# A change to a kernel

A Trainium2 kernel in raw Bass. Each change is traced through the code before it is run; then its result is given, and at the end why.

## The inputs

From the reference program:

~~~python
D_MODEL = 1024
BATCH = 1
SEQ = 128
DEPTH = 1
DEC_BATCH = 1
DEC_SEQ = 512
PAST_LEN = 128
GRID_W = 64
HEAD_DIM = 64
N_Q_HEADS = 8
N_KV_HEADS = 2
GQA_GROUP = N_Q_HEADS // N_KV_HEADS
D_ATTN = N_Q_HEADS * HEAD_DIM
D_KV = N_KV_HEADS * HEAD_DIM
RWKV_HEAD = 64
N_RWKV_HEADS = 8
D_RWKV = N_RWKV_HEADS * RWKV_HEAD
DECAY_LORA = 32
AAA_LORA = 32
GATE_LORA = 96
D_RWKV_IN = 3 * D_RWKV + 2 * DECAY_LORA + 2 * AAA_LORA + GATE_LORA
D_IN = D_ATTN + 2 * D_KV + D_RWKV_IN
D_MIX = D_ATTN + D_RWKV
RWKV_SPLITS = [D_RWKV, 2 * D_RWKV, 3 * D_RWKV, 3 * D_RWKV + 2 * DECAY_LORA, 3 * D_RWKV + 2 * DECAY_LORA + 2 * AAA_LORA]
N_GROUPS = 4
EXPERTS_PER_GROUP = 4
N_EXPERTS = N_GROUPS * EXPERTS_PER_GROUP
TOP_K_FINE = 2
D_EXPERT = 512
Q_BLOCK = 128
ROPE_THETA = 10000.0
NORM_EPS = 1e-6
GN_EPS = 64e-5
DECAY_SCALE = 0.6065306597
kernel_name = 'hymba_gqa_rwkv7_hmoe_diffusion_step'
~~~

The reference program's inputs, by name, type and shape:

~~~text
x_prompt: float32 [1, 128, 1024]
x_sample: float32 [1, 512, 1024]
cache_k: float32 [1, 1, 128, 2, 64]
cache_v: float32 [1, 1, 128, 2, 64]
state_rwkv: float32 [1, 1, 2, 8, 64, 64]
c: float32 [1, 1024]
c_ctx: float32 [1024]
w_mod: float32 [1, 1024, 6144]
b_mod: float32 [1, 6144]
norm1_g: float32 [1, 1024]
norm2_g: float32 [1, 1024]
w_in: float32 [1, 1024, 2528]
mu_shift: float32 [1, 2, 1760]
q_norm_g: float32 [1, 64]
k_norm_g: float32 [1, 64]
w0: float32 [1, 2, 512]
w_lora_up: float32 [1, 2, 32, 512]
a0: float32 [1, 2, 512]
a_lora_up: float32 [1, 2, 32, 512]
g_lora_up: float32 [1, 96, 512]
k_k: float32 [1, 512]
k_a: float32 [1, 512]
r_k: float32 [1, 8, 64]
ln_x_g: float32 [1, 512]
ln_x_b: float32 [1, 512]
w_out: float32 [1, 1024, 1024]
router_c: float32 [1, 1024, 4]
router_c_b: float32 [1, 4]
router_f: float32 [1, 1024, 16]
router_f_b: float32 [1, 16]
exp_gate: float32 [1, 16, 1024, 512]
exp_up: float32 [1, 16, 1024, 512]
exp_down: float32 [1, 16, 512, 1024]
~~~

## The kernel

This version passes the check below. Parts that the changes do not touch are left out, as marked.

~~~python
from contextlib import ExitStack
import numpy as np
import concourse.bass as bass
from concourse import mybir
F32 = mybir.dt.float32
I32 = mybir.dt.int32
ACT = mybir.ActivationFunctionType
ALU = mybir.AluOpType
AX = mybir.AxisListType
P = 128
D = 1024
KT = D // P
T_CTX, T_LAT = 128, 512
T = T_CTX + T_LAT
NTT = T // P
# ... lines 16 to 22 left out
NC4 = D_RWKV // P
# ... lines 24 to 29 left out
NG, EPG, NE = 4, 4, 16
# ... lines 31 to 43 left out
_CONST = {}
def _const_cols():
    at = 0
    for name, n in (("ident", P), ("sel", 2 * P), ("istack", C), ("upto", 2 * P), ("blockones", P),
                    ("spare", P), ("eye32", 32), ("eye16", 256),
                    ("rope_c", 4 * HD), ("rope_s", 4 * HD), ("nsel", 40), ("bsel", NTT * P),
                    ("ones", P), ("stricttri", P), ("prio", 4), ("tile_iota", NE), ("expert_row", NE),
                    ("tie", NE), ("rank_of", NE), ("cap_rows", NE), ("out_row", NE), ("gain_rows", 1)):
        _CONST[name] = (at, n)
        at += n
    _CONST["mask_s"] = (at, 8 * C)
    _CONST["row_iota"] = (at + 8 * C, P)
# ... lines 56 to 58 left out
def const_table():
    out = np.zeros((P, NCONST + 8 * C + P), np.float32)
    def put(name, value):
        a, n = _CONST[name]
        out[:, a:a + n] = np.asarray(value, np.float32).reshape(P, n)
    q = np.arange(P)
    half, pos = q // C, q % C
    put("ident", np.eye(P))
    put("istack", pos[:, None] == np.arange(C)[None])
    put("ones", np.ones((P, P)))
# ... lines 69 to 81 left out
    put("eye32", (q % 32)[:, None] == np.arange(32)[None])
# ... lines 83 to 118 left out
def build(nc, x_prompt, x_sample, cache_k, cache_v, state_rwkv, c, c_ctx, w_mod, b_mod, norm1_g, norm2_g, w_in,
# ... lines 120 to 123 left out
    with ctx:
# ... lines 125 to 131 left out
        ps = ctx.enter_context(nc.psum_tensor("ps", [P, 8, 512], F32))
        def view(at, *shape):
            n = int(np.prod(shape))
            assert at + n <= 53000, (at, n)
            v = arena[:, at:at + n]
            if len(shape) == 1:
                return v
            names = "abcdef"[:len(shape)]
            return v.rearrange("p (%s) -> p %s" % (" ".join(names), " ".join(names)), **dict(zip(names, shape)))
# ... lines 141 to 145 left out
        def cst(name, *shape):
            a, n = _CONST[name]
# ... lines 148 to 152 left out
        ident, istack, ones, blockones = cst("ident"), cst("istack"), cst("ones"), cst("blockones")
        stricttri = cst("stricttri")
        eye32 = cst("eye32")
        mask_s = view(_CONST["bsel"][0], 2, 2, 2 * C)
# ... lines 157 to 170 left out
        router = take(KT, NG + NE)
        rbias = take(NG + NE)
# ... lines 173 to 176 left out
        COND_AT = top[0]
        cond32 = take(KT, 35)
# ... lines 179 to 190 left out
        xg_d = nc.dram_tensor("gathered_tokens", (SPARE_ROW + P, D), F32, kind="Internal").ap()
        yg_d = nc.dram_tensor("expert_outputs", (NR * P, D), F32, kind="Internal").ap()
        mod_d = nc.dram_tensor("mod_scratch", (2, 4 * D), F32, kind="Internal").ap()
        MIX_SUMS_END = R + 4 * T + T + PAST + 8 * NC4 * T + 2 * NTT * D_RWKV + 24 * P + T + 120
        at = R
        xs = view(at, NTT, D); at += NTT * D
        shift1 = view(at, 2, D); gain1 = view(at + 2 * D, 2, D); at += 4 * D
        ring = view(at, 3, KT, 512); at += 3 * KT * 512
        hT = view(at, KT, T); at += KT * T
        htmp = view(at, 2, D); at += 2 * D
        raw = view(at, 2, T + 4); at += 2 * (T + 4)
        cond = view(at, 2, 2, KT); at += 4 * KT
# ... lines 203 to 225 left out
        def chunk_of(what):
            kind, j = what
            if kind in ("mod", "mod2"):
                at_j = 512 * (ORDER_MOD[j] if kind == "mod" else MOD1 + j)
                return w_mod[0][:, at_j:at_j + 512].rearrange("(p k) n -> p k n", k=KT), 512
# ... lines 231 to 253 left out
        g1bc = view(CB + NET * T + 2048, D)
        at = max(at, MIX_SUMS_END)
# ... lines 256 to 260 left out
        ksq = view(R + NTT * D + 640, NC4, T)
# ... lines 262 to 266 left out
        qn = view(R + NTT * D, NTT, 640)
        sq = qn
        hss, hrs = view(R + NTT * D + 3200, NTT, 10), view(R + NTT * D + 3250, NTT, 10)
        sq_ok, hss_ok, hstd_ok, qn_ok, kc_out, tq_mm, tq_ok = (sem(n) for n in (
            "sq_ok", "hss_ok", "hstd_ok", "qn_ok", "kc_out", "tq_mm", "tq_ok"))
        assert at <= 53000, at
# ... lines 273 to 278 left out
        small = [
# ... lines 280 to 286 left out
            (router[:, :, 0:NG], router_c[0].rearrange("(k p) n -> p k n", p=P)),
            (router[:, :, NG:], router_f[0].rearrange("(k p) n -> p k n", p=P)),
            (rbias[:, 0:NG], router_c_b[0].partition_broadcast(P)),
            (rbias[:, NG:], router_f_b[0].partition_broadcast(P)),
# ... lines 291 to 305 left out
        with nc.Block() as block:
            @block.sync
            def _(sp):
# ... lines 309 to 334 left out
                for g in range(2):
                    sp.wait_ge(row_ok, g + 1)
                    for cc in range(2):
                        sp.dma_start(mod_d[cc, 2048 * g:2048 * (g + 1)].rearrange("(j n) -> j n", n=512),
                                     mrow2[4 * cc:4 * cc + 4, g, :]).then_inc(st_row[g], 16)
# ... lines 340 to 342 left out
            def _(pool):
# ... lines 344 to 354 left out
                for g in range(2):
                    for cc in range(2):
                        pool.dma_start(brow2[4 * cc:4 * cc + 4, g, :], b_mod[0, 2048 * (1 + g):2048 * (2 + g)].rearrange(
# ... lines 358 to 361 left out
                for cc in range(2):
                    pool.dma_start(g2row[4 * cc:4 * cc + 2, :], norm2_g[0].rearrange("(j n) -> j n", n=512)).then_inc(ld_g2, 16)
            @block.scalar
            def _(act):
                for i, v in enumerate((c_ctx, c[0])):
                    act.dma_start(cond[:, 0, i, :], v.rearrange("(p k) -> p k", k=KT)).then_inc(ld_cond, 16)
# ... lines 368 to 373 left out
                def mod_copy(j):
# ... lines 375 to 377 left out
                    act.activation(modrow[:, j % 2, :], ps[:, j, :], ACT.Copy).then_inc(mod_cp, 1)
# ... lines 379 to 386 left out
                for j in range(2):
                    mod_copy(2 + j)
                    for cc in range(2):
                        act.wait_ge(bc_mm, 4 + 2 * j + cc + 1)
                        act.activation(shift1[:, cc, 512 * j:512 * (j + 1)], ps[:, 4 + 2 * j + cc, :], ACT.Copy).then_inc(bc_ok, 1)
                def h_turned(tt):
                    act.wait_ge(hT_mm, tt + 1)
                    b = 2 * (tt % 2)
                    act.activation(hT[:, :, tt * P:(tt + 1) * P],
                                   ps[:, b:b + 2, :].rearrange("p b (k t) -> p (b k) t", t=P), ACT.Copy).then_inc(hT_ok, 1)
                def q_out(tt):
                    act.wait_ge(qkv_mm, 2 * tt + 1)
                    act.activation(qk[:, tt, 0:512], ps[:, 4 + 2 * (tt % 2), :], ACT.Copy).then_inc(q_ok, 1)
# ... lines 400 to 412 left out
                def qk_turned(tt):
                    act.wait_ge(tq_mm, tt + 1)
                    if tt == 0:
                        act.activation(kT[:, T:T + PAST], ps[:, 6, P:2 * P], ACT.Copy)
                    act.activation(kT[:, tt * P:(tt + 1) * P], ps[:, 6, 0:P], ACT.Copy)
                    act.activation(qT[:, :, tt * P:(tt + 1) * P], ps[:, 7, :].rearrange("p (j t) -> p j t", t=P),
                                   ACT.Copy).then_inc(tq_ok, 1)
                act.wait_ge(ld_small, 16 * (len(small) + 8))
                act.wait_ge(raw_zero, 1)
                for n, e in enumerate(E_ORDER):
# ... lines 423 to 429 left out
                    act.activation(raw[0:m, u, 1:129], ps[0:m, 2 + u, 0:T_CTX], ACT.Copy)
                    act.activation(raw[0:m, u, 130:642], ps[0:m, u, :], ACT.Copy)
                    act.activation(rws[0:m, e, 0:T_CTX], ps[0:m, 2 + u, 0:T_CTX], ACT.Copy, scale=mu_c0[0:m, e:e + 1])
                    act.activation(rws[0:m, e, T_CTX:], ps[0:m, u, :], ACT.Copy, scale=mu_c0[0:m, e:e + 1]).then_inc(raw_ok, 1)
                    if 1 <= n <= NTT:
                        qk_turned(n - 1)
                    if n in COPY_AT:
                        g = COPY_AT[n]
                        act.wait_ge(mod2_mm, 4 * g + 4)
                        act.activation(modrow[:, g, :], ps[:, 4 + g, :], ACT.Copy).then_inc(mod2_cp, 1)
                    if n == 7:
# ... lines 441 to 446 left out
                        act.activation(lora_in[0:64, :], lora_in[64:128, :], ACT.Copy).then_inc(tanh_ok, 1)
# ... lines 448 to 455 left out
                for tt in range(NTT):
                    act.wait_ge(vt_mm, tt + 1)
                    act.activation(vt[:, tt].rearrange("q p j n -> q j p n"), ps[:, 2 * (tt % 2), :].rearrange("q (j p n) -> q j p n", j=NC4, p=2),
                                   ACT.Copy).then_inc(vt_ok, 1)
            @block.vector
            def _(dve):
# ... lines 462 to 472 left out
                for j in range(2):
                    for cc in range(2):
                        dve.wait_ge(bc_mm, 2 * j + cc + 1)
                        half = slice(512 * j, 512 * (j + 1))
                        dve.scalar_tensor_tensor(gain1[:, cc, half], ps[:, 4 + 2 * j + cc, :], 1.0, g1bc[:, half],
                                                 ALU.add, ALU.mult).then_inc(gain_ok, 1)
                dve.wait_ge(gain_ok, 4)
                def scaled(tt):
                    cc = 0 if tt == 0 else 1
                    one = slice(tt, tt + 1)
                    dve.wait_ge(act1, tt + 1)
                    dve.tensor_scalar(ssq[:, one], ssq[:, one], 1.0 / D, EPS, ALU.mult, ALU.add).then_inc(var_ok, 1)
                    dve.wait_ge(std_ok, tt + 1)
                    ch(dve.reciprocal(rstd[:, one], rstd[:, one]))
                    ch(dve.scalar_tensor_tensor(xs[:, tt, :], xs[:, tt, :], rstd[:, one], gain1[:, cc, :],
                                                ALU.mult, ALU.mult))
                def shifted(tt):
                    cc = 0 if tt == 0 else 1
                    if tt >= 2:
                        dve.wait_ge(hT_mm, tt - 1)
                    dve.tensor_tensor(htmp[:, tt % 2, :], xs[:, tt, :], shift1[:, cc, :], ALU.add).then_inc(h_ok, 1)
# ... lines 494 to 588 left out
            def _(pe):
                def four_columns(bank, what, row=0, first=True, last=True):
                    pe.wait_ge(ld_ring[slot_of(what)], landed(what))
                    for k in range(KT):
# ... lines 593 to 596 left out
                def spread_rows(j):
                    pe.wait_ge(modrow_ok, j + 1)
                    for cc in range(2):
                        if j >= 2:
                            pe.wait_ge(gain_ok, 2 * (j - 2) + cc + 1)
                        pe.matmul(ps[:, 4 + 2 * (j % 2) + cc, :], sel[:, cc, :], modrow[:, j % 2, :], start=True, stop=True).then_inc(bc_mm, 1)
                def h_turn(tt):
# ... lines 604 to 607 left out
                    for k in range(KT):
                        mm = pe.transpose(ps[:, b + k // 4, (k % 4) * P:(k % 4 + 1) * P], htmp[:, tt % 2, k * P:(k + 1) * P], ident)
                    mm.then_inc(hT_mm, 1)
                def q_project(tt, half):
# ... lines 612 to 618 left out
                    for k in range(KT):
                        mm = pe.matmul(ps[:, b + half, 0:w], hT[:, k, tt * P:(tt + 1) * P],
                                       ring[:, slot_of(("qkv", half)), k, 0:w], start=(k == 0), stop=(k == KT - 1))
# ... lines 622 to 637 left out
                def reduce_rows(g):
# ... lines 639 to 644 left out
                    pe.matmul(ps[0:8, 6, :], eye32[:, 0:8], modrow[:, g, :], start=True, stop=True).then_inc(red_mm, 1)
# ... lines 646 to 675 left out
                for n, e in enumerate(E_ORDER):
# ... lines 677 to 683 left out
                    for lo, hi, b in ((T_CTX, T, u), (0, T_CTX, 2 + u)):
                        for k in range(KT):
                            mm = pe.matmul(ps[0:m, b, 0:hi - lo], ring[:, slot_of(what), k, (e % 4) * P:(e % 4) * P + m],
                                           hT[:, k, lo:hi], start=(k == 0), stop=(k == KT - 1))
# ... lines 688 to 704 left out
        at = CHM + 8 * NC4 * T
# ... lines 706 to 712 left out
        assert at <= 53000 - 512, at
        attnT = [view(_CONST["rope_c"][0], 4, P), rws[:, 12, 0:4 * P].rearrange("p (j t) -> p j t", t=P)]
# ... lines 715 to 748 left out
        def halves(v):
# ... lines 750 to 779 left out
        def diag_out(act, to, banks, e0):
            return act.activation(to.rearrange("q c (p m) -> q p m c", p=2)[:, :, 4 * e0:4 * e0 + 8, :],
                                  ps[:, banks, 0:256].rearrange("q p (m c) -> q p m c", m=8), ACT.Copy, scale=-1.0)
# ... lines 783 to 792 left out
        assert SOLVE_END <= CB + 8 * T
# ... lines 794 to 798 left out
        with nc.Block() as block:
# ... lines 800 to 948 left out
            def _(act):
# ... lines 950 to 986 left out
                def turned(i, g):
# ... lines 988 to 992 left out
                    act.activation(probT[:, i % 2, g, 0:tiles].rearrange("p y t -> p (y t)"), whole(4, tiles * P), ACT.Copy).then_inc(pt_ok, 1)
# ... lines 994 to 1028 left out
                act.activation(probT_c.rearrange("p g j t -> p g (j t)"), ps[:, 4:6, :], ACT.Copy).then_inc(ct_ok, 1)
# ... lines 1030 to 1033 left out
                act.activation(attnT[0], ps[:, 7, :].rearrange("p (j t) -> p j t", t=P), ACT.Copy).then_inc(at_ok, 1)
# ... lines 1035 to 1040 left out
            def _(dve):
# ... lines 1042 to 1046 left out
                def bonus(c4):
# ... lines 1048 to 1050 left out
                    v_ = halves(rws[:, 8 + c4, :])
# ... lines 1052 to 1207 left out
        wout = view(CHM, 2, KT, 512)
        shift2, gate1, gain2 = (view(CHM + n * CHUNK, 2, D) for n in (8, NCH, NCH + 2))
# ... lines 1210 to 1226 left out
        with nc.Block() as block:
            @block.sync
            def _(sp):
                assert steps_until(1, 0, 2) <= 2 and steps_until(0, 0, 4) <= 4
                assert steps_until(1, 7, NCH) <= 6 and steps_until(1, 4, 7) <= 8
# ... lines 1232 to 1453 left out
            def _(act):
# ... lines 1455 to 1457 left out
                def kb_out(s):
                    for z in range(2):
                        act.wait_ge(t_mm[z], s + 1)
                        act.activation(KB[s % 2][:, z].rearrange("q j n -> q (j n)"), ps[:, BSN + z, :], ACT.Copy).then_inc(kb_ok[z], 1)
                def inverse_out(s):
                    act.wait_ge(xt_mm, s + 1)
                    act.activation(XTf[s % 2].rearrange("q h n -> q (h n)"), ps[:, BINV, 0:256], ACT.Copy, scale=-1.0).then_inc(xt_ok, 1)
# ... lines 1465 to 1473 left out
                for s in range(STEPS):
                    more = s + 1 < STEPS
                    act.wait_ge(rhs_mm, s + 1)
                    act.activation(all_heads(RHc), ps[:, BRHS, :], ACT.Copy).then_inc(rh_ok, 1)
                    act.wait_ge(d1_mm, s + 1)
                    act.activation(all_heads(U1), ps[:, BRHS, :], ACT.Copy).then_inc(u1_ok, 1)
# ... lines 1480 to 1483 left out
                    if s == 2:
                        act.wait_ge(so_mm, 1)
                        act.activation(stage_out.rearrange("p z j n -> p (z j n)"), ps[:, BDIAG, :], ACT.Copy).then_inc(so_ok, 1)
                    act.wait_ge(d2_mm, s + 1)
                    act.activation(all_heads(rows(UV[s % 2], 0)[:, 0]), rows(ps, 0)[:, BRHS, :], ACT.Copy).then_inc(u_ok[0], 1)
                    if s == 2:
                        act.wait_ge(ms_ok, 1)
                    for z in range(2):
                        if not visited(z, s):
                            q = token_half(z, s)
                            act.wait_ge(y_mm, s + 1)
                            act.activation(all_heads(rows(ytok, q)[:, chunk_at(z, s) // 2]), rows(ps, q)[:, BY, :], ACT.Copy).then_inc(y_ok[z], 1)
# ... lines 1496 to 1498 left out
            def _(dve):
# ... lines 1500 to 1519 left out
                def z_out(s):
                    dve.wait_ge(w4_mm, s + 1)
                    dve.tensor_tensor(Zc, ps[:, BINNER, 0:256].rearrange("q (h n) -> q h n", n=32),
                                      eye32.unsqueeze(1).to_broadcast([P, NHEAD, 32]), ALU.add).then_inc(z4_ok, 1)
# ... lines 1524 to 1585 left out
        h2 = [view(P + D, D), view(P, D), view(CB + HALF + 2 * D, D), view(CB + HALF + D, D), view(CB + HALF, D)]
        XS = 53000 - NTT * D
        xs2 = view(XS, NTT, D)
        gate2 = view(XS - 2 * D, 2, D)
        RING, PIECE = XS - 2 * D - 9 * KT * FE, KT * FE
        h2T = view(CB + HALF + 3 * D, 2, 4, P)
        def h2T_of(tt, k4):
            return h2T[:, tt % 2] if k4 else rwT[:, :, tt * P:(tt + 1) * P]
        assert YACC + NCH * NC4 * C <= XS - 2 * D and RING >= CB + HALF
        wg = [view(RING + j * PIECE, KT, FE) for j in (1, 7, 5)]
        wu = [view(RING + j * PIECE, KT, FE) for j in (2, 3, 6)]
        wd = [view(RING + j * PIECE, 4, D) for j in (8, 4, 0)]
        assert CB + HALF + 4 * D <= RING + PIECE and CB + 2 * HALF <= RING + PIECE and RING + 3 * PIECE <= CHM
        assert CHM + 2 * KT * 512 <= RING + 6 * PIECE and CHM + (NCH + 4) * CHUNK + HALF <= RING + 8 * PIECE
# ... lines 1600 to 1611 left out
        xg = [view(P, D), view(CB + D, D)]
        SEGS = [[] for _ in range(NR)]
        FIRST_ROUND, LAST_ROUND = [], []
        for n in range(NE):
            at, to = sum(CAPQ[:n]), sum(CAPQ[:n + 1])
            FIRST_ROUND.append(at // 4)
            LAST_ROUND.append((to - 1) // 4)
            for r in range(at // 4, (to - 1) // 4 + 1):
                lo, hi = max(at, 4 * r), min(to, 4 * r + 4)
                SEGS[r].append((n, lo - 4 * r, lo - at, hi - lo))
        def load_rows(eng, r):
            for n, c0, q0, nq in SEGS[r]:
                if n < len(FIXED):
                    src = xg_d[FIXED[n] * T + QROWS * q0:FIXED[n] * T + QROWS * (q0 + nq), :]
                else:
                    src = xg_d[bass.ds(row_at(eng, n) + QROWS * q0, QROWS * nq), :]
                eng.dma_start(xg[r % 2][QROWS * c0:QROWS * (c0 + nq)], src).then_inc(ld_xg[r % 2], 16)
        def rows_landed(r):
            return 16 * sum(len(SEGS[i]) for i in range(r % 2, r + 1, 2))
        lv = [LORA_AT]
        def small_view(*shape):
            v = view(lv[0], *shape)
            lv[0] += int(np.prod(shape))
            assert lv[0] <= LORA_AT + 4 * D_RWKV
            return v
        gmean, gvar = small_view(NCH * NC4), small_view(NCH * NC4)
        logits = small_view(NTT, NG + NE)
        mxc, m2c, gsum, m1f, m2f, e2 = (small_view(NTT) for _ in range(6))
# ... lines 1640 to 1645 stand in the diff
        offs = small_view(NTT + 1, NE)
        cnt, ntile, incl, one16, spare = (small_view(NE) for _ in range(5))
# ... lines 1648 to 1653 stand in the diff
         ec_ok, ex_ok, d2_ok, e2_ok, m_ok, rank_mm, slot_ok, table_ok, dve5, act5) = (sem(n) for n in (
             "ld_x5", "ld_mods2", "ld_gate2", "bl_ok", "gm_ok", "gsq_ok", "gv_ok",
             "gs_ok", "yn_ok", "yT_mm", "g_mm", "cat_ok", "mix_mm", "x2_ok",
             "ss_ok", "v2_ok", "sd2_ok", "h2_ok", "h2T_mm", "h2T_ok", "lg_mm",
# ... lines 1658 to 1667 stand in the diff
                load_wout(sp, 1)
                for tt in range(NTT):
                    src_x = x_prompt[0] if tt == 0 else x_sample[0, (tt - 1) * P:tt * P, :]
                    sp.dma_start(xs2[:, tt, :], src_x).then_inc(ld_x5, 16)
                for a, i in enumerate((2, 1)):
                    for cc in range(2):
                        sp.dma_start(mod_cols[:, a, cc, :], mod_d[cc, D * i:D * (i + 1)].rearrange("(k p) -> p k", p=P),
                                     allow_slow_non_contiguous=True).then_inc(ld_cols, 16)
                for i, dst, done in ((2, gain2, ld_m2), (1, shift2, ld_m2), (3, gate2, ld_g2b)):
                    for cc in range(2):
                        sp.dma_start(dst[:, cc, :], mod_d[cc, D * i:D * (i + 1)].partition_broadcast(P)).then_inc(done, 16)
                sp.dma_start(wu[0], exp_up[0, FIXED[0]].rearrange("(p k) n -> p k n", p=P)).then_inc(ld_u[0], 16)
                sp.wait_ge(cat_ok, NTT)
                sp.dma_start(wg[0], exp_gate[0, FIXED[0]].rearrange("(p k) n -> p k n", p=P)).then_inc(ld_g[0], 16)
                sp.dma_start(wd[0], exp_down[0, FIXED[0]].rearrange("(p k) n -> p k n", p=P)).then_inc(ld_d[0], 16)
                sp.wait_ge(mix_mm, 2 * NTT - 1)
                sp.dma_start(wg[1], exp_gate[0, FIXED[1]].rearrange("(p k) n -> p k n", p=P)).then_inc(ld_g[1], 16)
                sp.wait_ge(mix_mm, 2 * NTT)
                sp.dma_start(wu[1], exp_up[0, FIXED[1]].rearrange("(p k) n -> p k n", p=P)).then_inc(ld_u[1], 16)
                sp.wait_ge(ld_g2b, 32)
            @block.gpsimd
            def _(pool):
                for b, (t0, t1) in enumerate(BATCHES):
                    pool.wait_ge(slot_ok, b + 1)
                    for tt in range(t0, t1):
# ... lines 1693 to 1697 left out
            def _(act):
# ... lines 1699 to 1709 left out
                for c4 in range(NC4):
                    ins = act.activation(bonus2[:, c4, :], bonus2[:, c4, :], ACT.Identity, bias=lnbv[:, c4:c4 + 1])
                ins.then_inc(bl_ok, 1)
                for tt in range(2, NTT):
                    square(tt)
                    root(tt - 1)
                root(NTT - 1)
                def x2_turned(tt):
                    act.wait_ge(h2T_mm, 2 * tt + 1)
                    act.activation(h2T_of(tt, 0), ps[:, 6, :].rearrange("p (k t) -> p k t", t=P), ACT.Copy).then_inc(h2T_ok, 1)
                    if tt < NTT - 1:
                        act.wait_ge(h2T_mm, 2 * tt + 2)
                        act.activation(h2T_of(tt, 1), ps[:, 7, :].rearrange("p (k t) -> p k t", t=P), ACT.Copy).then_inc(h2T_ok, 1)
                def root_square(tt):
                    act.wait_ge(v2_ok, tt + 1)
                    act.activation(rstd[:, tt:tt + 1], ssq[:, tt:tt + 1], ACT.Sqrt).then_inc(sd2_ok, 1)
                def sum_squares(tt):
                    act.wait_ge(x2_ok, tt + 1)
                    act.activation(h2[tt], xs2[:, tt, :], ACT.Square, accum_out=ssq[:, tt:tt + 1]).then_inc(ss_ok, 1)
                    root_square(tt)
                def half_squares(tt, half):
                    if half:
                        act.wait_ge(x2_ok, tt + 1)
                    else:
# ... lines 1734 to 1751 stand in the diff
                act.activation(e2, e2, ACT.Exp).then_inc(e2_ok, 1)
                for b, (t0, t1) in enumerate(BATCHES):
                    act.wait_ge(scattered[b], 32 * (t1 - t0))
                load_rows(act, 0)
                act.wait_ge(table_ok, 1)
                load_rows(act, 1)
            @block.tensor
            def _(pe):
                def turn(tt):
                    pe.wait_ge(yn_ok, tt + 1)
                    if tt >= 2:
                        pe.wait_ge(cat_ok, tt - 1)
                    heads = yn[:, 2 * tt:2 * tt + 2].rearrange("p a b c -> p (a b c)")
                    for c4 in range(NC4):
                        mm = pe.transpose(ps[:, tt % 2, c4 * P:(c4 + 1) * P], heads[:, c4 * P:(c4 + 1) * P], ident)
                    mm.then_inc(yT_mm, 1)
                    for c4 in range(NC4):
# ... lines 1769 to 1780 stand in the diff
                        pe.wait_ge(x2_ok, tt - 1)
                    for half in range(2):
                        mix_half(tt, half, 0)
                def mix_rwkv(tt):
                    pe.wait_ge(cat_ok, tt + 1)
                    for half in range(2):
                        mix_half(tt, half, 1)
                def x2_turn(tt, halves=(0, 1)):
                    if tt == 0:
                        pe.wait_ge(cat_ok, NTT)
                    elif 0 in halves:
                        pe.wait_ge(h2T_ok, 2 * tt)
                    for half in halves:
                        if tt < NTT - 1 or half:
                            pe.wait_ge(x2_ok, tt + 1)
                        else:
                            pe.wait_ge(x2a_ok, 1)
                        for k in range(4):
                            mm = pe.transpose(ps[:, 6 + half, k * P:(k + 1) * P], xs2[:, tt, (4 * half + k) * P:(4 * half + k + 1) * P], ident)
                        mm.then_inc(h2T_mm, 1)
                def base_logits():
                    pe.wait_ge(rw_ok, 1)
# ... lines 1803 to 1819 stand in the diff
                    n, at = (t1 - t0) * NE, rank_at(b)
                    chosen = Msum[:, t0:t1, :].rearrange("p t e -> p (t e)")
                    pe.matmul(ps[:, 4 + b % 2, at:at + n], stricttri, chosen, start=True, stop=True)
                    pe.matmul(ps[:, 4 + b % 2, at + P:at + P + n], ones, chosen, start=True, stop=True).then_inc(rank_mm, 1)
                pe.wait_ge(ld_at, 64)
                pe.wait_ge(ld_wout[0], 192)
                mix_half(0, 0, 0)
                mix_half(1, 0, 0)
                turn(0)
                turn(1)
                pe.wait_ge(ld_wout[1], 48)
                mix_half(0, 1, 0)
                mix_half(1, 1, 0)
                mix_rwkv(0)
                turn(2)
                mix_rwkv(1)
                turn(3)
                mix_attn(2)
                turn(4)
                mix_rwkv(2)
# ... lines 1840 to 1864 stand in the diff
                ch = Chain(dve, dve5)
                def bc(v, n):
                    return v.unsqueeze(2).to_broadcast([P, v.shape[1], n])
                def tile_of(v, tt):
                    return v[:, 2 * tt:2 * tt + 2].rearrange("p a b c -> p (a b) c")
                def centre(tt):
                    ya, gm = tile_of(yacc, tt), gmean[:, 8 * tt:8 * tt + 8]
                    ch(dve.tensor_reduce(gm, ya, AX.X, ALU.add))
                    ch(dve.tensor_scalar(gm, gm, 1.0 / C, None, ALU.mult))
                    dve.tensor_tensor(ya, ya, bc(gm, C), ALU.subtract).then_inc(gm_ok, 1)
                def spread(tt):
                    gv = gvar[:, 8 * tt:8 * tt + 8]
                    dve.wait_ge(gsq_ok, tt + 1)
                    ch(dve.tensor_reduce(gv, tile_of(yn, tt), AX.X, ALU.add))
                    dve.tensor_scalar(gv, gv, 1.0 / C, GN_EPS, ALU.mult, ALU.add).then_inc(gv_ok, 1)
                def scaled(tt):
                    gv = gvar[:, 8 * tt:8 * tt + 8]
                    dve.wait_ge(gs_ok, tt + 1)
                    ch(dve.reciprocal(gv, gv))
                    dve.tensor_tensor(tile_of(yn, tt), tile_of(yacc, tt), bc(gv, C), ALU.mult).then_inc(yn_ok, 1)
                def by_c4(v):
                    return v.rearrange("p (a t) -> p a t", t=P)
                def cat(tt):
                    tok = slice(tt * P, (tt + 1) * P)
                    t5 = rwT[:, :, tok]
# ... lines 1890 to 1896 left out
                def routing_weights():
                    dve.wait_ge(ld_cols, 64)
                    for cc in range(2):
                        ins = dve.tensor_tensor(shift_w[:, cc], router, mod_cols[:, 1, cc].unsqueeze(2).to_broadcast([P, KT, NG + NE]), ALU.mult)
                    ins.then_inc(rw_ok, 1)
                    for cc in range(2):
                        ins = dve.tensor_tensor(route_w[:, cc], router, mod_cols[:, 0, cc].unsqueeze(2).to_broadcast([P, KT, NG + NE]), ALU.mult)
                    ins.then_inc(rw_ok, 1)
                def base_row():
                    dve.wait_ge(base_mm, 1)
                    both = ps[:, 1, 160:160 + 2 * KT * (NG + NE)].rearrange("p (c k n) -> p c n k", c=2, k=KT)
                    for cc in range(2):
                        ins = dve.tensor_reduce(base[:, cc], both[:, cc], AX.X, ALU.add)
                    ch(ins)
                    ch(dve.tensor_tensor(base, base, rbias.unsqueeze(1).to_broadcast([P, 2, NG + NE]), ALU.add))
                def residual(tt, halves=(0, 1)):
                    cc = 0 if tt == 0 else 1
# ... lines 1914 to 1917 left out
                    for half in halves:
                        cols = slice(512 * half, 512 * half + 512)
                        dve.wait_ge(mix_mm, 2 * tt + 1 + half)
                        ch(dve.tensor_tensor(h2[tt][:, cols], ps[:, b + half, :], gate1[:, cc, cols], ALU.mult))
                        ins = dve.tensor_tensor(xs2[:, tt, cols], xs2[:, tt, cols], h2[tt][:, cols], ALU.add)
                        if half or tt == NTT - 1:
                            ins.then_inc(x2_ok if half else x2a_ok, 1)
                def scale_of(tt):
                    if tt < NTT - 1:
                        dve.wait_ge(ss_ok, tt + 1)
                    else:
                        dve.wait_ge(ss_ok, NTT + 1)
                        ch(dve.tensor_tensor(ssq[:, tt:tt + 1], ssq_half[:, 0:1], ssq_half[:, 1:2], ALU.add))
                    dve.tensor_scalar(ssq[:, tt:tt + 1], ssq[:, tt:tt + 1], 1.0 / D, EPS, ALU.mult, ALU.add).then_inc(v2_ok, 1)
                    dve.wait_ge(sd2_ok, tt + 1)
                    ch(dve.reciprocal(rstd[:, tt:tt + 1], rstd[:, tt:tt + 1]))
                def turned_half(tt):
                    dve.wait_ge(h2T_mm, 2 * tt + 2)
                    dve.tensor_copy(h2T_of(tt, 1), ps[:, 7, :].rearrange("p (k t) -> p k t", t=P)).then_inc(h2c_ok, 1)
                def normed(tt):
                    cc = 0 if tt == 0 else 1
                    ch(dve.scalar_tensor_tensor(h2[tt], xs2[:, tt, :], rstd[:, tt:tt + 1], gain2[:, cc, :], ALU.mult, ALU.mult))
                    dve.tensor_tensor(h2[tt], h2[tt], shift2[:, cc, :], ALU.add).then_inc(h2_ok, 1)
                def first_max(hot, eq, vals, mx, m2):
                    n = vals.shape[1]
                    ch(dve.tensor_reduce(mx, vals, AX.X, ALU.max))
                    ch(dve.tensor_tensor(eq, vals, bc(mx, 4), ALU.is_equal))
                    ch(dve.tensor_tensor(eq, eq, cst("prio").unsqueeze(1).to_broadcast([P, n, 4]), ALU.mult))
                    ch(dve.tensor_reduce(m2, eq, AX.X, ALU.max))
# ... lines 1947 to 1953 stand in the diff
                    ch(ins)
                    lc = logits[:, ts, 0:NG]
                    first_max(ghot[:, ts], eqc[:, ts], lc, mxc[:, ts], m2c[:, ts])
                    dve.tensor_tensor(expc[:, ts], lc, bc(mxc[:, ts], 4), ALU.subtract).then_inc(ec_ok, 1)
                    by_group = logits[:, ts, NG:].rearrange("p t (g e) -> p t g e", g=NG)
                    picked = ghot[:, ts].unsqueeze(3).to_broadcast([P, n, NG, EPG])
                    ch(dve.tensor_tensor(prod[:, ts].rearrange("p t (g e) -> p t g e", g=NG), by_group, picked, ALU.mult))
                    ch(dve.tensor_reduce(lsel[:, ts], prod[:, ts].rearrange("p t (g e) -> p t e g", g=NG), AX.X, ALU.add))
                    first_max(hot1[:, ts], eq1[:, ts], lsel[:, ts], m1f[:, ts], m2c[:, ts])
                    ch(dve.scalar_tensor_tensor(l2[:, ts], hot1[:, ts], -BIG, lsel[:, ts], ALU.mult, ALU.add))
                    first_max(hot2[:, ts], eq1[:, ts], l2[:, ts], m2f[:, ts], m2c[:, ts])
                    dve.tensor_tensor(e2[:, ts], m2f[:, ts], m1f[:, ts], ALU.subtract).then_inc(d2_ok, 1)
                    for r, hot in ((0, hot1), (1, hot2)):
                        ins = dve.tensor_tensor(E12[:, r, ts].rearrange("p t (g e) -> p t g e", g=NG),
                                                hot[:, ts].unsqueeze(2).to_broadcast([P, n, NG, EPG]), picked, ALU.mult)
                    ch(ins)
                    dve.tensor_tensor(Msum[:, ts], E12[:, 0, ts], E12[:, 1, ts], ALU.add).then_inc(m_ok, 1)
                def place_rows(b, t0, t1):
                    n, ts = t1 - t0, slice(t0, t1)
                    dve.wait_ge(rank_mm, b + 1)
                    at, bank = rank_at(b), ps[:, 4 + b % 2]
                    for tt in range(t0, t1):
                        ch(dve.tensor_tensor(offs[:, tt + 1], offs[:, tt], bank[:, at + P + (tt - t0) * NE:at + P + (tt - t0 + 1) * NE], ALU.add))
                    ch(dve.tensor_tensor(posn[:, ts], bank[:, at:at + n * NE].rearrange("p (t e) -> p t e", e=NE), offs[:, ts], ALU.add))
                    ch(dve.tensor_tensor(prod2[:, :, ts], E12[:, :, ts], posn[:, ts].unsqueeze(1).to_broadcast([P, 2, n, NE]), ALU.mult))
                    ch(dve.tensor_reduce(slot_f[:, :, ts], prod2[:, :, ts], AX.X, ALU.add))
                    dve.tensor_copy(slot_i[:, :].rearrange("p (r t) -> p r t", r=2)[:, :, ts], slot_f[:, :, ts]).then_inc(slot_ok, 1)
                centre(0)
                centre(1)
                spread(0)
                centre(2)
                scaled(0)
                spread(1)
                centre(3)
                scaled(1)
                cat(0)
                spread(2)
                centre(4)
                scaled(2)
                cat(1)
                spread(3)
                scaled(3)
# ... lines 1996 to 2001 stand in the diff
                scale_of(0)
                normed(0)
                cat(3)
                residual(1)
                cat(4)
                scale_of(1)
                normed(1)
                ch(dve.memset(one16, 1.0))
                ch(dve.tensor_copy(offs[:, 0], cst("expert_row")))
                residual(2)
                base_row()
                scale_of(2)
                normed(2)
                residual(3)
                choose(0, 0, 2)
                scale_of(3)
                normed(3)
                place_rows(0, 0, 2)
                choose(1, 2, 4)
                residual(4, (0,))
                residual(4, (1,))
                turned_half(4)
                scale_of(4)
                place_rows(1, 2, 4)
# ... lines 2026 to 2038 left out
        yo, hid, xgT, sg, hidT = view(CB, D), view(CB + 2 * D, FE), view(P + D, KT, P), view(P + 2 * D, FE), view(LORA_AT + 4 * D_RWKV, 4, P)
        assert CB + 2 * D + FE <= RING and P + 2 * D + FE <= _CONST["prio"][0] and lv[0] <= LORA_AT + 4 * D_RWKV
# ... lines 2041 to 2049 left out
        assert LAST_ROUND[NE - 3] == STORED and NE % 3 == 1 and not STORED % 2
# ... lines 2051 to 2057 left out
        row_parts = [wg[1].rearrange("p k n -> p (k n)")[:, D * i:D * (i + 1)] for i in range(4)]
        row_parts += [wu[1].rearrange("p k n -> p (k n)")[:, D * i:D * (i + 1)] for i in range(4)]
# ... lines 2060 to 2062 left out
        y_gated, y_plain = [flat0[:, D * i:D * (i + 1)] for i in range(2)], [flat1[:, D * (i + 1):D * (i + 2)] for i in range(2)]
# ... lines 2064 to 2066 left out
        one_choice = view(CB + 2 * D + FE, P)
        slot_a, slot_b = view(LORA_AT + 5 * D_RWKV, 2, P), xg[0].rearrange("p (c t) -> p c t", t=P)
        assert CB + 2 * D + FE + P <= RING and KT * (NG + NE) + NG + NE + 2 * NTT + 2 * NC4 * NCH >= 2 * P
        rel = small_view(3, 2, NTT)
# ... lines 2071 to 2077 left out
        o_by_slot, o_by_row = flat0[:, 0:NTT * P].rearrange("p (t s) -> p t s", s=P), flat0[:, D:D + NTT * P].rearrange("p (t s) -> p t s", s=P)
        o_scaled = flat0[:, 2 * D:3 * D]
# ... lines 2080 to 2088 left out
        with nc.Block() as block:
# ... lines 2090 to 2145 left out
            def _(pe):
                def x_turn(r):
                    pe.wait_ge(ld_xg[r % 2], rows_landed(r))
                    for k in range(KT):
                        mm = pe.transpose(ps[:, XT0 + k // 4, (k % 4) * P:(k % 4 + 1) * P], xg[r % 2][:, k::KT], ident)
                    mm.then_inc(xgT_mm, 1)
                def gate_up(r):
                    pe.wait_ge(xgT_ok, r + 1)
                    for w, b, landed_, done in ((wg, GA, ld_g, g6_mm), (wu, UP, ld_u, u6_mm)):
# ... lines 2155 to 2157 left out
                        for k in range(KT):
                            for c, m, n in tiles_of(r):
                                mm = pe.matmul(ps[c:c + m, b, :], xgT[:, k, c:c + m], w[n % 3][:, k, :], start=(k == 0), stop=(k == KT - 1))
# ... lines 2161 to 2233 left out
                with pe.If(more > 0):
# ... lines 2235 to 2237 left out
                    with pe.Fori(0, NOV) as j:
                        with pe.If(j < more):
                            pe.wait_ge(o_acc, j * NTT + 1)
                            pe.wait_ge(o_rows, j * 16 + 16)
                            for k in range(KT):
                                mm = pe.transpose(ps[:, XT0 + k // 4, (k % 4) * P:(k % 4 + 1) * P], xg[0][:, k::KT], ident)
# ... lines 2244 to 2246 left out
                            for k in range(KT):
                                mm = pe.matmul(ps[:, GA, :], xgT[:, k, :], wg[OSLOT][:, k, :], start=(k == 0), stop=(k == KT - 1))
                            mm.then_inc(o_gm, 1)
                            pe.wait_ge(o_up, j * 16 + 16)
                            for k in range(KT):
                                mm = pe.matmul(ps[:, UP, :], xgT[:, k, :], wu[OSLOT][:, k, :], start=(k == 0), stop=(k == KT - 1))
# ... lines 2253 to 2279 left out
            def _(act):
# ... lines 2281 to 2283 left out
                def x_out(r):
                    act.wait_ge(xgT_mm, r + 1)
                    act.activation(xgT, ps[:, XT0:XT0 + 2, :].rearrange("p b (k t) -> p (b k) t", t=P), ACT.Copy).then_inc(xgT_ok, 1)
                def oh_out(b):
                    act.wait_ge(oh_mm, b + 1)
                    dst = (slot_a, slot_b[:, 0:4], slot_b[:, 4:8])[b]
                    act.activation(dst, ps[:, 7, 0:P * len(BATCHES7[b])].rearrange("p (c t) -> p c t", t=P), ACT.Copy).then_inc(oh_ok, 1)
                def y_late(i):
                    for half in range(2):
                        act.wait_ge(late_mm, 2 * i + half + 1)
                        act.activation(y_plain[i][:, 512 * half:512 * half + 512], ps[:, YB[i][half], :], ACT.Copy).then_inc(yc_ok, 1)
                def h_out(r):
                    act.wait_ge(hT6_mm, r + 1)
                    act.activation(hidT if r < NR - 1 else hidT_last, ps[:, HT, :].rearrange("p (k t) -> p k t", t=P), ACT.Copy).then_inc(hT6_ok, 1)
                def y_out(r):
# ... lines 2299 to 2301 left out
                    act.activation(yo[:, 0:512], ps[:, Y0, :], ACT.Copy).then_inc(yo_a, 1)
# ... lines 2303 to 2326 left out
                with act.If(more > 0):
                    act.wait_ge(y7, 2 * NTT)
                    with act.Fori(0, NOV) as j:
                        with act.If(j < more):
# ... lines 2331 to 2333 left out
                            act.activation(xgT, ps[:, XT0:XT0 + 2, :].rearrange("p b (k t) -> p (b k) t", t=P), ACT.Copy).then_inc(o_xo, 1)
# ... lines 2335 to 2337 left out
                            act.activation(hidT, ps[:, HT, :].rearrange("p (k t) -> p k t", t=P), ACT.Copy).then_inc(o_ho, 1)
                            act.wait_ge(o_ym, j + 2)
                            act.activation(yo[:, 0:512], ps[:, Y0, :], ACT.Copy).then_inc(o_ya, 1)
                            act.wait_ge(o_mt, j + 1)
                            act.activation(o_by_slot, ps[:, XT0:XT0 + 2, :].rearrange("p b (c t) -> p (b c) t", t=P)[:, 0:NTT], ACT.Copy).then_inc(o_oh, 1)
                            act.wait_ge(o_acc, j * NTT + NTT + 1)
                            act.activation(sg[:, 0:1], sg[:, 0:1], ACT.Copy)
            @block.vector
            def _(dve):
# ... lines 2347 to 2404 left out
                def weigh(t0, t1):
                    ts = slice(t0, t1)
# ... lines 2407 to 2478 left out
                with dve.If(more > 0):
                    with dve.Fori(0, NOV) as j:
                        with dve.If(j < more):
# ... lines 2482 to 2497 left out
                            for tt in range(NTT):
                                cc = 0 if tt == 0 else 1
                                dve.wait_ge(o_acc, j * NTT + tt + 1)
                                dve.wait_ge(o_fm, j * NTT + tt + 1)
                                step(dve.tensor_tensor(halves7(o_scaled), halves7(gate2[:, cc]), ps[:, (GA, Y0)[tt % 2]:(GA, Y0)[tt % 2] + 2, :], ALU.mult))
# ... lines 2503 to 2508 left out
_OUTS = [((1, T_CTX, D), 'float32'), ((1, T_LAT, D), 'float32'), ((1, 1, T_CTX, NKV, HD), 'float32'),
# ... lines 2510 to 2527 left out
~~~

## The check

Each version is built for the chip and then run in the instruction-level simulator with its race detector on. The run must end, and the outputs must be finite and agree with the reference within bounds. A version can fail by a data race, a semaphore race, a deadlock, NaN or inf, wrong values, a read of memory that it has not written, or a refusal by the build. The simulator fills memory that was never written with NaN and refuses most reads of bytes that still belong to an earlier tile.

## Change 1, to the kernel above

~~~diff
--- before.py
+++ after.py
@@ -1640,6 +1640,7 @@
         eqc, ghot, expc, lsel, eq1, hot1, l2, hot2 = (small_view(NTT, 4) for _ in range(8))
         prod = small_view(NTT, NE)
         route_w, shift_w = view(COND_AT, 2, KT, NG + NE), view(lv[0], 2, KT, NG + NE)
+        route_flat = view(COND_AT, 2 * KT * (NG + NE) + 12)
         E12, prod2 = small_view(2, NTT, NE), small_view(2, NTT, NE)
         mod_cols, base, ssq_half = small_view(2, 2, KT), small_view(2, NG + NE), small_view(2)
         Msum, posn = small_view(NTT, NE), small_view(NTT, NE)
@@ -1648,6 +1649,9 @@
         key, rank, over, capE, outE, ovsum, ovpos = (small_view(NE) for _ in range(7))
         sq, sq2 = small_view(NE, NE), small_view(NE, NE)
         plan_f, over_f = small_view(2, NE), small_view(1 + 2 * NOV)
+        four_sums = small_view(NG + NE)
+        part_logits = view(P + 2 * D, 2, P)
+        assert P + 2 * D + 2 * P <= _CONST["ones"][0]
         back_f, limit_f = small_view(2, NTT), small_view(2, NTT)
         (ld_x5, ld_m2, ld_g2b, bl_ok, gm_ok, gsq_ok, gv_ok,
          gs_ok, yn_ok, yT_mm, g_mm, cat_ok, mix_mm, x2_ok, ss_ok, v2_ok, sd2_ok, h2_ok, h2T_mm, h2T_ok, lg_mm,
@@ -1658,10 +1662,13 @@
              "ec_ok", "ex_ok", "d2_ok", "e2_ok", "m_ok", "rank_mm", "slot_ok", "table_ok", "dve5", "act5"))
         scattered = [sem("scattered_0"), sem("scattered_1")]
         scattered.append(sem("scattered_2"))
+        parts_ok = act5
         ld_cols, rw_ok, base_mm, x2a_ok, h2c_ok = sem("ld_mod_columns"), sem("route_w_ok"), sem("base_mm"), sem("x2_half_ok"), sem("turned_half_ok")
         BATCHES = ((0, 2), (2, 4), (4, NTT))
         def rank_at(b):
             return 2 * P if b == 2 else 0
+        def part_at(tt):
+            return 2 * P + (tt % 2) * P
         with nc.Block() as block:
             @block.sync
             def _(sp):
@@ -1734,18 +1741,28 @@
                         act.wait_ge(x2a_ok, 1)
                     cols = slice(512 * half, 512 * half + 512)
                     act.activation(h2[tt][:, cols], xs2[:, tt, cols], ACT.Square, accum_out=ssq_half[:, half:half + 1]).then_inc(ss_ok, 1)
+                def logits_out(tt):
+                    act.wait_ge(lg_mm, 2 * tt + 1)
+                    if tt >= 2:
+                        act.wait_ge(lg_mm, 2 * tt - 2)
+                    act.activation(part_logits[:, tt % 2], ps[:, 0, part_at(tt):part_at(tt) + P], ACT.Copy).then_inc(parts_ok, 1)
                 sum_squares(0)
                 sum_squares(1)
                 x2_turned(0)
+                logits_out(0)
                 sum_squares(2)
                 x2_turned(1)
+                logits_out(1)
                 x2_turned(2)
                 sum_squares(3)
+                logits_out(2)
                 x2_turned(3)
+                logits_out(3)
                 half_squares(4, 0)
                 x2_turned(4)
                 half_squares(4, 1)
                 root_square(4)
+                logits_out(4)
                 act.wait_ge(ec_ok, len(BATCHES))
                 act.activation(expc, expc, ACT.Exp).then_inc(ex_ok, 1)
                 act.wait_ge(d2_ok, len(BATCHES))
@@ -1769,12 +1786,12 @@
                         mm = pe.matmul(ps[:, 6 + tt % 2, c4 * P:(c4 + 1) * P], glora[0:GATE_LORA, c4 * P:(c4 + 1) * P],
                                        gate_in[0:GATE_LORA, tt * P:(tt + 1) * P], start=True, stop=True)
                     mm.then_inc(g_mm, 1)
-                def mix_half(tt, half, k4):
+                def mix_half(tt, half, k4, js=range(NC4)):
                     b = 2 + 2 * (tt % 2) + half
-                    for j in range(NC4):
+                    for j in js:
                         mm = pe.matmul(ps[:, b, :], catT[k4][:, j, tt * P:(tt + 1) * P], wout[:, half, NC4 * k4 + j, :],
                                        start=(k4 == 0 and j == 0), stop=(k4 == 1 and j == NC4 - 1))
-                    if k4:
+                    if k4 and NC4 - 1 in js:
                         mm.then_inc(mix_mm, 1)
                 def mix_attn(tt):
                     if tt >= 2:
@@ -1803,17 +1820,26 @@
                     pe.wait_ge(cat_ok, NTT)
                     pe.matmul(ps[:, 1, 160:160 + 2 * KT * (NG + NE)], ones, shift_w.rearrange("p c k n -> p (c k n)"),
                               start=True, stop=True).then_inc(base_mm, 1)
-                def route_logits(tt):
+                def part_logits_of(tt, halves=(0, 1)):
                     cc = 0 if tt == 0 else 1
                     pe.wait_ge(rw_ok, 2)
-                    for k in range(KT):
-                        if tt < NTT - 1 or k < 4:
-                            pe.wait_ge(h2T_ok, 2 * tt + 1 + k // 4)
+                    if tt >= 2:
+                        pe.wait_ge(parts_ok, tt - 1)
+                    for half in halves:
+                        if tt < NTT - 1 or half == 0:
+                            pe.wait_ge(h2T_ok, 2 * tt + 1 + half)
                         else:
                             pe.wait_ge(h2c_ok, 1)
-                        mm = pe.matmul(ps[:, (0, 0, 1, 1, 0)[tt], tt * 32:tt * 32 + NG + NE], h2T_of(tt, k // 4)[:, k % 4, :],
-                                       route_w[:, cc, k, :], start=(k == 0), stop=(k == KT - 1))
-                    mm.then_inc(lg_mm, 1)
+                        for g in range(4):
+                            at = (cc * KT + 4 * half + g) * (NG + NE)
+                            mm = pe.matmul(ps[32 * g:32 * g + 32, 0, part_at(tt):part_at(tt) + P], route_flat[:, at:at + 32], h2T_of(tt, half)[:, g, :],
+                                           start=(half == 0), stop=(half == 1))
+                    if 1 in halves:
+                        mm.then_inc(lg_mm, 1)
+                def logits_of(tt):
+                    pe.wait_ge(parts_ok, tt + 1)
+                    pe.matmul(ps[:, (0, 0, 1, 1, 0)[tt], tt * 32:tt * 32 + NG + NE], part_logits[:, tt % 2], four_sums,
+                              start=True, stop=True).then_inc(lg_mm, 1)
                 def ranks(b, t0, t1):
                     pe.wait_ge(m_ok, b + 1)
                     pe.wait_ge(x2_ok, NTT - 1)
@@ -1840,25 +1866,32 @@
                 base_logits()
                 x2_turn(0)
                 mix_attn(3)
-                route_logits(0)
+                part_logits_of(0)
                 x2_turn(1)
+                logits_of(0)
                 mix_rwkv(3)
-                route_logits(1)
+                part_logits_of(1)
                 x2_turn(2)
+                logits_of(1)
                 pe.wait_ge(x2_ok, 3)
                 mix_half(4, 0, 0)
                 x2_turn(3)
-                route_logits(2)
+                part_logits_of(2)
                 ranks(0, 0, 2)
                 mix_half(4, 1, 0)
-                route_logits(3)
+                logits_of(2)
+                part_logits_of(3)
                 pe.wait_ge(cat_ok, NTT)
-                mix_half(4, 0, 1)
+                mix_half(4, 0, 1, (0, 1))
+                logits_of(3)
+                mix_half(4, 0, 1, (2, 3))
                 mix_half(4, 1, 1)
                 x2_turn(4, (0,))
+                part_logits_of(4, (0,))
                 ranks(1, 2, 4)
                 x2_turn(4, (1,))
-                route_logits(4)
+                part_logits_of(4, (1,))
+                logits_of(4)
                 ranks(2, 4, NTT)
             @block.vector
             def _(dve):
@@ -1947,7 +1980,7 @@
                     ch(dve.tensor_tensor(hot, eq, bc(m2, 4), ALU.is_equal))
                 def choose(b, t0, t1):
                     n, ts = t1 - t0, slice(t0, t1)
-                    dve.wait_ge(lg_mm, t1)
+                    dve.wait_ge(lg_mm, 2 * t1)
                     for tt in range(t0, t1):
                         ins = dve.scalar_tensor_tensor(logits[:, tt], ps[:, (0, 0, 1, 1, 0)[tt], tt * 32:tt * 32 + NG + NE], rstd[:, tt:tt + 1],
                                                        base[:, 0 if tt == 0 else 1], ALU.mult, ALU.add)
@@ -1996,6 +2029,7 @@
                 cat(2)
                 spread(4)
                 scaled(4)
+                dve.tensor_copy(four_sums, eye32[:, 0:NG + NE])
                 routing_weights()
                 residual(0)
                 dve.wait_ge(ld_m2, 64)
~~~

### Trace

1. The diff, hunk by hunk.
 - Views: `route_flat` is 332 columns at COND_AT. `four_sums` is 20 columns. `part_logits` is 256 columns at P+2D, with an assert.
 - `parts_ok = act5`. `part_at(tt)` gives column 256 or 384.
 - ACT: `logits_out(tt)` copies bank 0 to `part_logits`, five times.
 - PE: `mix_half` takes `js`. `route_logits` becomes `part_logits_of` (bank 0, four partition quadrants) plus `logits_of` (bank 0 or 1). Each increments `lg_mm`. The call order is rewritten.
 - DVE: `choose` waits `2 * t1`. A `tensor_copy` fills `four_sums`.

2. Arithmetic. Part g puts 32 columns of `route_flat` against h2T slice g on partitions 32g..32g+31. Halves 0 and 1 accumulate k = g and k = 4+g. `four_sums[q, n]` is 1 where q%32 == n for n < 20, so `logits_of` yields the sum over g of row 32g+n. Rows 20..31 of each quadrant have zero weight. The result equals the old eight-step sum.

3. Are the extra columns readable? The largest `at` is (8+7)*20 = 300, which reads 300..331. `route_w` writes 320 columns. Columns 320..331 belong to a take after `cond32` (280 columns), whose lines are left out. Finite junk there meets zero weights; NaN would spread. The printed code does not decide it.

4. Space. With C = 64, the constants run ident 0, sel 128, istack 384, upto 448, blockones 704, spare 832, eye32 960, eye16 992, rope_c 1248, rope_s 1504, nsel 1760, bsel 1800, ones 2440. `part_logits` is 2176..2431, so the assert holds (2432 <= 2440). h2[0] is 1152..2175 and h2[1] is 128..1151, neither touching it. The bsel bytes served `mask_s` in an earlier block. The small-view total has hidden members, so it cannot be formed.

5. Does h2[1] destroy eye32 (960..991) before it is copied? `dve.tensor_copy(four_sums, eye32[:, 0:NG + NE])` stands before `residual(0)`, while h2[1] is first written by `residual(1)` and by `sum_squares(1)` after x2_ok 2. The copy is earlier on DVE, and a `ch` in `residual(0)` increments dve5 on a later DVE instruction and waits for it, which covers the copy before `residual(1)`; PE reaches `four_sums` only past `rw_ok` 2, which later DVE instructions signal. This closes.

6. Semaphore values. lg_mm: part0 1, logits0 2, part1 3, logits1 4, part2 5, logits2 6, part3 7, logits3 8, part4 9, logits4 10. `logits_out(tt)` waits 2tt+1: 1, 3, 5, 7, 9, correct. `choose(0,0,2)` waits 4, `choose(1,2,4)` 8, the last 10. `logits_out(2)` also waits 2, so logits0 has read `part_logits` slot 0. part2 waits parts_ok 1, so its PSUM columns 256..383 were copied out. Whether the left-out ACT lines also increment act5 cannot be read; no printed one does.

7. Deadlock? First trip: x2_turn(0), mix_attn(3) (x2_ok 2), part0 (h2T_ok 2), ACT `logits_out(0)`, logits0. Middle: part1 needs h2T_ok 4, from `x2_turned(1)` after `sum_squares(2)`, which needs x2_ok 3 from `residual(2)`; that needs mix_mm 6, issued early. x2_turn(3) needs x2_ok 4 from `residual(3)`, which needs mix_mm 8 from mix_rwkv(3), ahead of it. part3 needs h2T_ok 8, and ACT gets there after `logits_out(2)`, fed by part2. Last: part4 half 1 needs h2c_ok from `turned_half(4)`, fed by x2_turn(4,(1,)); logits4 needs parts_ok 5. No cycle.

8. Accumulation bits. Could a start flag in bank 0 fall between halves of one part group? Only tile 4 is split, and between come ranks(1) in bank 5 and x2_turn in bank 7. Bank 0 stays untouched. The four groups sit in different quadrants, which the Trainium skill's PSUM page calls independent. `mix_half(4,0,1)` is split around logits3 in bank 1, leaving bank 2's bits alone, and mix_mm increments only with j = 3. Values hold.

9. h2T reuse. `x2_turned(2)` half 1 overwrites slot 0, last read by part0; it waits h2T_mm 6, from x2_turn(2), issued after part0 and part1. Tile 3 likewise follows part1, and tile 4 follows part2. PE completes matmuls in program order, so these close.

10. Bank 0 between engines. The old table `(0, 0, 1, 1, 0)[tt]` put tiles 2 and 3 in bank 1, so DVE's `choose(0)` could read bank 0 while PE wrote the next tiles. Now every part group writes bank 0. ACT against PE: logits_out(0) and (1) are closed by the next `logits_of`, which waits parts_ok tt+1 before another bank 0 write. For tile 2, ranks(0) uses bank 4, mix uses bank 3, and logits2 waits parts_ok 3. For tile 3, banks 2 and 1 behave the same way.

11. DVE against PE. `choose(0, 0, 2)` reads bank 0 columns 0..19 and 32..51 on all partitions, after lg_mm 4 and `residual(3)`. PE passes x2_turn(3) once x2_ok is 4, also from `residual(3)`, then runs `part_logits_of(2)` into bank 0, columns 256..383, all four quadrants. Its waits are rw_ok 2, parts_ok 1, h2T_ok 5 and 6. None comes from `choose(0)`; the first such wait, m_ok 1, is in `ranks(0, 0, 2)`, one line later on PE. Nothing orders that read and write. The columns differ, but the PSUM page says a TensorE write and a VectorE read in one bank and quadrant collide at any address and must be guarded by bank and quadrant. In the likely timing, x2_turn(3)'s eight transposes delay the write past the two short reads, but that is chance.

12. Other new pairs. `logits_out(2)` on ACT may also read bank 0 beside `choose(0)`'s reads. part4 half 0 comes after x2a_ok, thus after `choose(0)`. `choose(1)` reads bank 1 after logits3, with no later bank 1 write.

13. Weighing. Counts, values and deadlock close. Unseen are columns 320..331 and any other use of act5. The printed fault is part2's write into bank 0 unordered with `choose(0)`'s read, where the former code used another bank. A checker that orders PSUM by bank should stop there first; one that looks only at bytes or actual overlap would let it through. The forecast is a race on PSUM bank 0.

Verdict before the run: it fails with a data race (chance of passing: 38 in 100).

### Result

The version failed with a data race.

~~~text
PsumBankConflict: PSUM bank conflict (core 0): PE WRITE(ps) and the earlier DVE READ(ps) both use PSUM bank 0, partitions 0-31, and nothing orders them: the earlier instruction is DVE instruction #581 and engine PE is only synchronized with DVE instructions through #579.
Prior Instruction I-6662 : DVE TensorScalarPtr out=[dt.float32@arena_set+3099:[[53000, 128], [1, 20]]] in=[dt.float32@ps_set+32:[[4096, 128], [1, 20]], dt.float32@arena_set+5745:[[53000, 128], [1, 1]], dt.float32@arena_set+3821:[[53000, 128], [1, 20]]] op0=AluOpType.mult reverse0=False op1=AluOpType.add reverse1=False apply_transpose=False is_tensor_scalar_addr=False is_scalar_tensor_tensor=True is_tensor_tensor_scan=False negate_second_output=False  update:S[dve5]++1
Current Instruction I-6402 :  PE Matmult wait:S[h2T_ok]>=5 out=[dt.float32@ps_set+256:[[4096, 32], [1, 128]]] in=[dt.float32@arena_set+6513:[[53000, 128], [1, 128]], dt.float32@arena_set+6009:[[53000, 128], [1, 32]]] start_tensor_calc=True stop_tensor_calc=False tile_size=(128, 32) tile_position=(0, 0) 
~~~

## Trying a fix

Step 11 found this. DVE #581 reads `ps` at offset 32, tile 1's logits in `choose(0, 0, 2)`. The PE matmul waiting for `h2T_ok` 5 writes offset 256, the first of `part_logits_of(2)`. PE knows DVE only through #579, likely `residual(3)`. The repair tried here orders that write after both reads.

~~~diff
--- before.py
+++ after.py
@@ -1877,4 +1877,5 @@
                 mix_half(4, 0, 0)
                 x2_turn(3)
+                pe.wait_ge(ec_ok, 1)
                 part_logits_of(2)
                 ranks(0, 0, 2)
~~~

`ec_ok` reaches 1 after both bank 0 reads of `choose(0, 0, 2)`, so tile 2's writes and then `logits_out(2)` follow them. `choose(0, 0, 2)` needs `lg_mm` 4 and earlier DVE work, all fed by PE lines before the wait, so no cycle appears. Later bank 0 writes follow in PE order. No space or count changes. A hidden use of act5 or a later fault behind this first one remains the risk. Chance of passing: 88 in 100.

The patched version passed the check.

The run confirms that `pe.wait_ge(ec_ok, 1)` removes the race without a deadlock; the patched version was not run on a chip. It cures the fault and keeps the change, giving up tile 2's overlap with the first `first_max`. `ranks(0, 0, 2)` placed first would order it too, through `m_ok`. "all fed by PE lines before the wait" is false: SP's DMAs feed `ld_m2`, ACT feeds `sd2_ok`.

## Why change 1 failed

The deciding rule stands on the Trainium skill's PSUM page: a TensorE write and a VectorE read are guarded by bank and quadrant, and separate columns do not help. Before the change, `(0, 0, 1, 1, 0)[tt]` put the matmuls of tiles 2 and 3 in bank 1, away from the reads of `choose(0, 0, 2)`.

On a chip an actual overlap raises `PSUM_COLLISION` and can corrupt the read, by the same page. How often the two overlap was not run.

The trace in hindsight. The forecast was right, and step 11 decided it.

Step 12 is false: "`logits_out(2)` on ACT may also read bank 0 beside `choose(0)`'s reads". ACT runs `sum_squares(3)` first; its `root_square(3)` waits for v2_ok 4, which `scale_of(3)` raises after `choose(0, 0, 2)` on DVE. That pair was ordered even in the failing version.

Step 3 left columns 320..331 open, and step 6 other uses of act5, both on left-out lines. The patched version keeps both as they were, and neither fails this check. Step 11's remark on likely timing was a guess that no run tested.

To carry over. When a change moves matmul outputs to another PSUM bank, list the other engines' reads and writes of that bank and quadrant, at any column, and find the wait that orders each with the new write.
